# Encoder layer with mLSTM, attention, gated merge, feed-forward and final norm

A Trainium2 kernel in Tile, and a series of changes to it. Each change is traced through the code, then its result is given.

The kernel carries two groups of 512 tokens (`G = 2`) through an mLSTM mixer, eight-head attention, a gated merge, a feed-forward part and a final normalisation. Most matmul operands are split into a high and a low F32R part, and in `proj1` three matmuls per slice accumulate in a PSUM bank that VectorE or ScalarE then evacuates. The merge and feed-forward products use a seven-product block scheme (`Seven`, `Ops`, `chain`), whose operands, named in `NAMES`, are quadrants or combinations of four quadrants. Most SBUF tiles come from `Slots` pools with a fixed number of slots per tag and PSUM banks from `Banks`, while many intermediate results go through DRAM tiles. The framework generates the semaphores from data dependencies, and where `pinned[0]` is True the engine instructions also keep program order.

## The inputs

The reference program's inputs, by name, type and shape:

~~~text
x_prompt: float32 [1, 512, 1024]
x_sample: float32 [1, 512, 1024]
p_prompt: float32 [1, 1, 512, 256]
p_sample: float32 [1, 1, 512, 256]
g_mix: float32 [1, 1024]
w_in: float32 [1, 1024, 5712]
b_gate: float32 [1, 16]
conv_w: float32 [1, 5, 1024]
g_mhead: float32 [1, 1024]
w_mo: float32 [1, 1024, 1024]
g_q: float32 [1, 256]
w_uq: float32 [1, 256, 1536]
g_kv: float32 [1, 256]
w_ukv: float32 [1, 256, 2048]
w_ao: float32 [1, 1024, 1024]
w_out: float32 [1, 1024, 1024]
g_ffn: float32 [1, 1024]
w_gate: float32 [1, 1024, 2816]
w_up: float32 [1, 1024, 2816]
w_down: float32 [1, 2816, 1024]
w_ple: float32 [1, 256, 1024]
w_ple_gate: float32 [1, 1024, 1024]
g_final: float32 [1024]
~~~

## The kernel

This version passes the check below. Parts that the changes do not touch are left out, as marked.

~~~python
from contextlib import ExitStack
import concourse.bass as bass
import concourse.tile as tile
from concourse import mybir
from concourse._compat import with_exitstack
F32 = mybir.dt.float32
F32R = mybir.dt.float32r
I32 = mybir.dt.int32
AF = mybir.ActivationFunctionType
ALU = mybir.AluOpType
PSUM = bass.MemoryType.PSUM
DRAM = bass.MemoryType.DRAM
P = 128
T = 512
NB = T // P
G = 2
D = 1024
KD = D // P
MH = 4
AH = 8
FF = 2816
NF = FF // P
EPS = 1e-6
NEG = -1.0e30
MAGIC = 0x5F3759DF
FF_PARTS = [8, 8, 6]
COLS = dict(
# ... lines 28 to 30 left out
NCOL = 80
# ... lines 32 to 51 left out
FWD_OFF = [0, 4, 7, 9]
BWD_OFF = [0, 1, 3, 6]
@with_exitstack
def encoder_kernel(ctx: ExitStack, tc: tile.TileContext, a):
    nc = tc.nc
    pinned = [False]
    class Engine:
        def __init__(self, e):
            self.e = e
        def __getattr__(self, name):
            f = getattr(self.e, name)
            if not pinned[0]:
                return f
            def call(*args, **kw):
                r = f(*args, **kw)
                tc.keep_in_program_order(r)
                return r
            return call
    V, S, E, GP = (Engine(e) for e in (nc.vector, nc.scalar, nc.tensor, nc.gpsimd))
    cp = ctx.enter_context(tc.tile_pool(name="const", bufs=1))
    sm = ctx.enter_context(tc.tile_pool(name="sm", bufs=1))
    dr = ctx.enter_context(tc.tile_pool(name="dr", bufs=1, space=DRAM))
    ids = [0]
    def nm(s):
        ids[0] += 1
        return f"{s}_{ids[0]}"
    class Slots:
        def __init__(self, name, side=None, **bufs):
            self.ctx = ExitStack()
            self.pool = self.ctx.enter_context(tc.tile_pool(name=name, bufs=1, side=side, reuse_waits="tile"))
            self.bufs = bufs
        def __call__(self, tag, n, dt=F32, shape=(P, T)):
            return self.pool.tile(list(shape), dt, name=nm(n), tag=tag, bufs=self.bufs[tag])
        def close(self):
            self.ctx.close()
    WP = Slots("WP", wst=2, whi=2, wlo=2)
    EV = Slots("EV", ch=2, bk=2)
    class Banks:
        def __init__(self, name, bufs, tags):
            self.ctx = ExitStack()
            self.pool = self.ctx.enter_context(tc.tile_pool(name=name, bufs=1, space=PSUM, reuse_waits="tile"))
            self.bufs = bufs
            self.tags = {n: t for t, ns in tags.items() for n in ns.split()}
        def __call__(self, n):
            t = self.tags[n]
            return self.pool.tile([P, T], F32, name=nm(n), tag=t, bufs=self.bufs[t])
    pb = [None]
    def banks(name, bufs, **tags):
        if pb[0]:
            pb[0].ctx.close()
        pb[0] = Banks(name, bufs, tags) if name else None
    def bank(n="mm"):
        return pb[0](n)
    banks("P1", dict(mm=2, sc=2, tp=2, bc=2), mm="mm", sc="sT nm", tp="ssc tpc vtp ht", bc="bc bd rbc")
    cols = cp.tile([P, NCOL], F32, name="cols")
    nc.sync.dma_start(cols, a["cols"])
    ident = cp.tile([P, P], F32, name="ident")
    def col(name, i=0):
        o = COLS[name][0] + i
        return cols[:, o : o + 1]
    one = cp.tile([P, 1], F32, name="one")
    GP.memset(one, 1.0)
    onesr = cp.tile([P, P], F32R, name="onesr")
    GP.tensor_copy(out=onesr, in_=one.to_broadcast([P, P]))
    ones = onesr.bitcast(F32)
    first = cp.tile([P, 1], F32, name="first")
    S.activation(out=first, in_=one, func=AF.Copy, scale=one)
    rcol = [cp.tile([P, 2 * NB], F32, name=f"rcol{g}") for g in range(G)]
    hg = cp.tile([P, 8], F32, name="hg")
    V.tensor_scalar(out=hg, in0=cols[:, 24:32], scalar1=0.5, scalar2=None, op0=ALU.mult)
    def lo_of(out, src, hi, e=V):
        e.tensor_tensor(out=out, in0=src, in1=hi.bitcast(F32), op=ALU.subtract)
    def split(src, sl, tag, n, e=V):
        hi = sl(tag, n + "h", F32R)
        S.copy(hi, src)
        lo = sl(tag, n + "l", F32R)
        lo_of(lo, src, hi, e)
        return hi, lo
    def weight(src):
        n = src.shape[-1]
        st = WP("wst", "wst", F32, (P, 1024))
        nc.sync.dma_start(st[:, :n], src)
        hi = WP("whi", "whi", F32R, (P, 1024))
        S.copy(hi[:, :n], st[:, :n])
        lo = WP("wlo", "wlo", F32R, (P, 1024))
        lo_of(lo[:, :n], st[:, :n], hi[:, :n])
        return hi, lo
    last_mm = [None]
    def proj1(w, x, nk=KD, off=0, bn="mm", tok=slice(0, T), mid=None):
        whi, wlo = w
        bk = bank(bn)[:, tok]
        for k in range(nk):
            c = slice(off + k * P, off + (k + 1) * P)
            if mid and k == nk - 3:
                mid()
            hi, lo = (v[:, tok] for v in x[k])
            E.matmul(bk, whi[:, c], hi, start=k == 0, stop=False)
            E.matmul(bk, whi[:, c], lo, start=False, stop=False)
            last_mm[0] = E.matmul(bk, wlo[:, c], hi, start=False, stop=k == nk - 1)
        return bk
    def w8(name):
        return weight(a["w8"][W8[name]])
    def rsqrt(src, n, scale):
        w = 8 if n <= 8 else 32
        def tl(k, dt=F32, bufs=2):
            return sm.tile([P, w], dt, name=nm(k), tag=f"{k}{w}", bufs=1 if w != 8 or k in ("ri", "ru", "rv") else bufs)[:, :n]
# ... lines 158 to 176 left out
        return y2
    def sumsq(pc, sqs, b0=0, nb=NB):
        for i in range(nb):
            for k, q in enumerate(sqs):
                E.matmul(
                    pc[:, 2 * i : 2 * i + 2], q[:, (b0 + i) * P : (b0 + i + 1) * P], ones[:, 0:2],
                    start=k == 0, stop=k == len(sqs) - 1,
                )
    def spread(r, diag, b0=0, nb=NB):
        rh = sm.tile([P, 8], F32R, name=nm("rh"), tag="rh", bufs=2)[:, 0 : 2 * nb]
        V.tensor_copy(out=rh, in_=r)
        rl = sm.tile([P, 8], F32, name=nm("rl"), tag="rl", bufs=2)[:, 0 : 2 * nb]
# ... lines 189 to 199 left out
        return bc
    def spread_f32(r, b0=0, nb=NB, bn="rbc"):
        bc = bank(bn)
        for i in range(nb):
            E.matmul(
                bc[:, (b0 + i) * P : (b0 + i + 1) * P], r[:, 2 * i : 2 * i + 1].to_broadcast([P, P]), ident,
                start=True, stop=True,
            )
        return bc[:, b0 * P : (b0 + nb) * P]
    def rstd_bank(sqs, n, sl, keep=None, b0=0, nb=NB):
        pc = bank("ssc")
        sumsq(pc, sqs, b0, nb)
        r = rsqrt(pc[:, 0 : 2 * nb], 2 * nb, 1.0 / n)
        if keep is not None:
            V.tensor_copy(out=keep, in_=r)
        return spread(r, lambda: sl("tr", "diag", F32R), b0, nb)
    class SumSq:
        def __init__(self, sl, tag):
            self.sl, self.tag, self.sq = sl, tag, []
        def add(self, src, keep=False, tok=slice(0, T)):
            q = self.sl(self.tag, "sq")
            S.activation(out=q[:, tok], in_=src[:, tok], func=AF.Square)
            if self.sq and not keep:
                V.tensor_tensor(out=self.sq[0][:, tok], in0=self.sq[0][:, tok], in1=q[:, tok], op=ALU.add)
            else:
                self.sq.append(q)
        def rstd_bank(self, n, b0=0, nb=NB):
            return rstd_bank(self.sq, n, self.sl, None, b0, nb)
    def gsplit(src, gcol, sl, tag, n):
        hi = sl(tag, n + "h", F32R)
        S.activation(out=hi, in_=src, func=AF.Copy, scale=gcol)
        lo = sl(tag, n + "l", F32R)
        V.scalar_tensor_tensor(out=lo, in0=src, scalar=gcol, in1=hi.bitcast(F32), op0=ALU.mult, op1=ALU.subtract)
        return hi, lo
    LAT = Slots("LAT", "right", raw=8)
    H = Slots("H", h=32, rs=2)
    MC = Slots("MC", sel=2)
    X0 = Slots("X0", x=16, raw=2, tr=15)
    R = Slots("R", "right", r=12, tr=2)
    h, rs1 = [], []
    xs = [[X0("x", "x") for _ in range(KD)] for _ in range(G)]
    def norm_x(g):
        q = xs[g]
        for k in range(KD):
            S.activation(out=q[k], in_=q[k], func=AF.Square)
        for i, j in ((0, 1), (2, 3), (4, 5), (6, 7), (0, 2), (4, 6), (0, 4)):
            V.tensor_tensor(out=q[i], in0=q[i], in1=q[j], op=ALU.add)
        t = H("rs", "rs1")
        S.copy(t, rstd_bank(q[:1], D, X0, rcol[g]))
        rs1.append(t)
    def raw(bk, sl=LAT):
        t = sl("raw", "raw")
        S.copy(t, bk)
        return t
    def split_k(g, k):
        h[g].append(gsplit(xs[g][k], col("g_mix", k), H, "h", "h"))
    early = {}
    wst = WP("wst", "wst", F32, (P, 1024))
    half = [slice(0, T), slice(T, 2 * T)]
    for k in range(KD):
        nc.sync.dma_start(xs[0][k], a["x0"][k])
        if k in (0, 2):
            nc.sync.dma_start(wst[:, half[k // 2]], a["w8"][W8["gate"]][:, half[k // 2]])
    wq = WP("wst", "wst", F32, (P, 1024))
    nc.sync.dma_start(wq, a["w8"][W8["cq0"]])
    for k in range(KD):
        nc.sync.dma_start(xs[1][k], a["x1"][k])
    nc.sync.dma_start(ident, a["ident"])
    pinned[0] = True
    warm = bank("sT")
    for _ in range(WARM):
        E.matmul(warm, onesr, onesr[:, None, :].to_broadcast([P, NB, P]), start=True, stop=True)
    h += [[], []]
    whi, wlo = (WP(n, n, F32R, (P, 1024)) for n in ("whi", "wlo"))
    for k in range(KD):
        split_k(0, k)
        if k in (0, 2):
            c = half[k // 2]
            S.copy(whi[:, c], wst[:, c])
            lo_of(wlo[:, c], wst[:, c], whi[:, c])
    bk = proj1((whi, wlo), h[0])
    qhi, qlo = (WP(n, n, F32R, (P, 1024)) for n in ("whi", "wlo"))
    S.copy(qhi, wq)
    lo_of(qlo, wq, qhi)
    for k in range(4):
        split_k(1, k)
    early["gate", 0] = raw(bk, X0)
    bk = proj1((qhi, qlo), h[0])
    for k in range(4, KD):
        split_k(1, k)
    early["cq0", 0] = raw(bk)
    early["gate", 1] = raw(proj1((whi, wlo), h[1]), X0)
    early["cq0", 1] = raw(proj1((qhi, qlo), h[1]))
    pinned[0] = False
    norm_x(0)
    norm_x(1)
    def hproj(w, g, out, bk=None):
        V.tensor_tensor(out=out, in0=rs1[g], in1=proj1(w, h[g]) if bk is None else bk, op=ALU.mult)
        return out
    gsd = [dr.tile([64, T], F32, name=f"gsd{g}") for g in range(G)]
    rid = [dr.tile([16, T], F32, name=f"rid{i}") for i in range(2)]
    lfd = dr.tile([16, T], F32, name="lfd")
# ... lines 302 to 315 left out
    nmr = MC.pool.tile([P, T], F32R, name="nmr")
    mcols = [MC.pool.tile([P, 5, NB, 2, 4], F32, name=f"mcols{g}") for g in range(G)]
    identr = MC.pool.tile([P, P], F32R, name="identr")
    V.tensor_copy(out=identr, in_=ident)
    aug = MC.pool.tile([P, 2, NB, 2], F32, name="aug")
    GP.memset(aug, 0.0)
    GP.memset(aug[:, 0, :, 0:1], 1.0)
    esel = MC.pool.tile([P, 64], F32, name="esel")
    nc.sync.dma_start(esel, a["esel"])
    masks = []
    for d in range(2):
        st = R("tr", "mst")
        nc.sync.dma_start(st[:, 0:P], a["mask"][d])
        m = MC.pool.tile([P, P], F32R, name=f"mask{d}")
        V.tensor_copy(out=m, in_=st[:, 0:P])
        masks.append(m)
    def row(n):
        return R("r", n)[0:64]
    def dense(n):
        return R.pool.tile([P, 64], F32, name=n)
# ... lines 336 to 356 left out
    def flip(dst, src):
        V.tensor_copy(out=dst[0:32], in_=src[0:32])
        V.tensor_copy(out=dst[32:64], in_=src[32:64, ::-1])
# ... lines 360 to 368 left out
    A = [row(f"A{d}") for d in range(NB)]
    V.tensor_tensor(out=A[0], in0=ri, in1=b, op=ALU.subtract)
    M = row("M")
    mprev = sm.tile([64, 4], F32, name="mprev")
# ... lines 373 to 413 left out
    hzd = [[dr.tile([P, T], F32, name=f"hzd{g}_{c}") for c in range(8)] for g in range(G)]
    mst = [None] * MH
    def mlstm_proj(hd):
# ... lines 417 to 461 left out
        for g in range(G):
            (qh, ql), (kh, kl) = qk[g]
            st = []
            for j in range(NB):
# ... lines 466 to 469 left out
                E.matmul(bk, kl[:, c], qh, start=False, stop=True)
                s = M1("S", "st")
                S.activation(out=s, in_=bk, func=AF.Copy, scale=0.25 * P**-0.5)
                st.append(s)
            sts.append(st)
        to = [[None] * 2 for _ in range(G)]
        for c in range(2):
            w = w8(f"o{2 * hd + c}")
            for g in range(G):
                to[g][c] = hproj(w, g, M1("to", "to"))
                S.activation(out=to[g][c], in_=to[g][c], func=AF.Tanh, scale=0.5)
                hc = hg[:, 2 * hd + c : 2 * hd + c + 1]
                S.activation(out=to[g][c], in_=to[g][c], func=AF.Identity, scale=hc, bias=hc)
        mst[hd] = (sts, va, to)
    def mlstm_chain(hd, g):
        sts, va, to = mst[hd]
        st = sts[g]
        hm = M2("hm", "hm", F32, (P, NB, 256))
        ssq = sm.tile([P, NB], F32, name=nm("ssm"), tag="ssm", bufs=2)
        dn = sm.tile([P, 2 * NB], F32, name=nm("dn"), tag="dn", bufs=2)
        rc = sm.tile([P, 2 * NB], F32, name=nm("rc"), tag="rc", bufs=2)
        for d in range(2):
# ... lines 492 to 521 left out
            for i in range(NB):
# ... lines 523 to 542 left out
                else:
# ... lines 544 to 546 left out
                    )
                    S.activation(out=bk[:, 0:256], in_=hm[:, i, :], func=AF.Square, accum_out=ssq[:, i : i + 1])
        rs = rsqrt(ssq, NB, 1.0 / 256)
        for i in range(NB):
            V.tensor_scalar(out=hm[:, i, :], in0=hm[:, i, :], scalar1=rs[:, i : i + 1], scalar2=None, op0=ALU.mult)
        for c in range(2):
            tp = bank("ht")
            for i in range(NB):
                E.transpose(tp[:, i * P : (i + 1) * P], hm[:, i, c * P : (c + 1) * P], ident)
            zt = EV("ch", "hz")
            V.tensor_tensor(out=zt, in0=to[g][c], in1=tp, op=ALU.mult)
            nc.sync.dma_start(hzd[g][2 * hd + c], zt)
    def lat_norms():
        pairs = [(n, gn, g) for n, gn in (("ckv", "g_kv"), ("cq", "g_q")) for g in range(G)]
        pc = bank("ssc")
        for j, (n, gn, g) in enumerate(pairs):
            sq = [M1("tr", "sq") for _ in range(2)]
            for i in range(2):
                S.activation(out=sq[i], in_=early[f"{n}{i}", g], func=AF.Square)
            GP.tensor_tensor(out=sq[0], in0=sq[0], in1=sq[1], op=ALU.add)
            sumsq(pc[:, 8 * j : 8 * j + 8], sq[:1])
        ro = sm.tile([P, 32], F32, name="ro")
        for j, (n, gn, g) in enumerate(pairs):
            c = slice(8 * j, 8 * j + 8)
            V.tensor_tensor(out=ro[:, c], in0=pc[:, c], in1=rcol[g], op=ALU.mult)
            V.tensor_tensor(out=ro[:, c], in0=ro[:, c], in1=rcol[g], op=ALU.mult)
        r = rsqrt(ro, 32, 1.0 / 256)
        for j, (n, gn, g) in enumerate(pairs):
            c = slice(8 * j, 8 * j + 8)
            V.tensor_tensor(out=r[:, c], in0=r[:, c], in1=rcol[g], op=ALU.mult)
            bc = spread(r[:, c], lambda: M1("tr", "diag", F32R))
            for i in range(2):
                t = early[f"{n}{i}", g]
                V.scalar_tensor_tensor(out=t, in0=t, scalar=col(gn, i), in1=bc, op0=ALU.mult, op1=ALU.mult)
# ... lines 581 to 588 left out
    tmd = [[dr.tile([P, T], F32, name=f"tmd{g}_{c}") for c in range(KD)] for g in range(G)]
    tad = [[dr.tile([P, T], F32, name=f"tad{g}_{c}") for c in range(KD)] for g in range(G)]
    def merge_gate(name, dst, c):
        w = w8(f"{name}{c}")
        for g in range(G):
            t = hproj(w, g, EV("bk", "tg"))
            S.activation(out=t, in_=t, func=AF.Tanh, scale=0.5)
            nc.sync.dma_start(dst[g][c], t)
    bulk = [(n, d, c) for c in range(KD) for n, d in (("gm", tmd), ("ga", tad))]
    for _ in range(BULK[0]):
        merge_gate(*bulk.pop(0))
    M2.close()
    M1.close()
    MC.close()
    banks("P2", dict(mm=2, pj=1, sc=2, tp=2, av=1), mm="mm", pj="pj", sc="sc", tp="pt", av="av")
    Q = Slots("Q", tr=3, qkv=12, qst=4, p=3, ph=1, pl=1)
    QL = Slots("QL", lat=16)
    lat = {}
    for n in ("ckv", "cq"):
        lat[n] = [[split(early[f"{n}{i}", g], QL, "lat", n) for i in range(2)] for g in range(G)]
    LAT.close()
    WX = Slots("WX", "right", wst=2, s3=2, wp=1)
    vd = [[dr.tile([NB, P, T], F32, name=f"vd{g}{i}") for i in range(2)] for g in range(G)]
    for half in range(2):
        whi, wlo = weight(a["wv"][half])
        for g in range(G):
            for i in range(NB):
# ... lines 616 to 625 left out
    ozd = [[dr.tile([P, T], F32, name=f"ozd{g}_{c}") for c in range(AH)] for g in range(G)]
    cos = Q.pool.tile([P, T], F32, name="cos")
    nc.sync.dma_start(cos, a["cos"])
    sin = Q.pool.tile([P, T], F32, name="sin")
    nc.sync.dma_start(sin, a["sin"])
    def rope(src, nblk):
        n = 32 * nblk
        r = Q("tr", "rp")
        V.tensor_tensor(out=r[0:n], in0=src[0:n], in1=cos[0:n], op=ALU.mult)
        s = Q("tr", "rs")
        for i in range(nblk):
            o = i ^ 1
            V.tensor_tensor(
                out=s[32 * o : 32 * o + 32], in0=src[32 * i : 32 * i + 32], in1=sin[32 * i : 32 * i + 32], op=ALU.mult
            )
        V.tensor_tensor(out=r[0:n], in0=r[0:n], in1=s[0:n], op=ALU.add)
        return r
    kst = []
    for g in range(G):
        gs = Q("tr", "gs")
        nc.sync.dma_start(gs[0:64], gsd[g])
        r = rope(gs, 2)
        kh = Q.pool.tile([P, T], F32R, name=f"kh{g}")
        kl = Q.pool.tile([P, T], F32R, name=f"kl{g}")
# ... lines 650 to 655 left out
    qst = [[None] * 2 for _ in range(G)]
    def attn_proj(hd, g, wa):
        if hd % 2 == 0:
            r = rope(proj1(wa, lat["cq"][g], 2, 0, "pj"), 4)
            st0 = Q("qst", "qs0", F32R)
            st1 = Q("qst", "qs1", F32R)
            S.copy(st0[0:64], r[0:64])
            S.copy(st1[64:128], r[64:128])
            V.tensor_tensor(out=st0[64:128], in0=r[0:64], in1=st0[0:64].bitcast(F32), op=ALU.subtract)
            V.tensor_tensor(out=st1[0:64], in0=r[64:128], in1=st1[64:128].bitcast(F32), op=ALU.subtract)
            qst[g] = [st0, st1]
        qn = split(proj1(wa, lat["cq"][g], 2, 256, "pj"), Q, "qkv", "qn")
        kn = split(proj1(wa, lat["ckv"][g], 2, 512, "pj"), Q, "qkv", "kn")
        vt = Q("tr", "avt")
        c = hd % 4 * P
        nc.sync.dma_start(vt.rearrange("p (a b) -> p a b", a=NB), vd[g][hd // 4].rearrange("a p c -> p a c")[:, :, c : c + P])
        vn = split(vt, Q, "qkv", "vn", GP)
        return qn, kn, vn, qst[g][hd % 2]
    def attn(hd, g, ops):
        (qh, ql), (nh, nl), (vh, vl), q2 = ops
        kh, kl = kst[g]
        ph = Q("ph", "aph", F32R, (P, NB, T))
        pl = Q("pl", "apl", F32R, (P, NB, T))
        for i in range(NB):
            c = slice(i * P, (i + 1) * P)
            bk = bank("sc")
            E.matmul(bk, qh[:, c], nh, start=True, stop=False)
            E.matmul(bk, qh[:, c], nl, start=False, stop=False)
            E.matmul(bk, ql[:, c], nh, start=False, stop=False)
            E.matmul(bk, q2[:, c], kh, start=False, stop=False)
            E.matmul(bk, q2[:, c], kl, start=False, stop=True)
            mx = sm.tile([P, 4], F32, name=nm("mx"), tag="mx", bufs=4)
            V.tensor_reduce(out=mx[:, 0:1], in_=bk, axis=mybir.AxisListType.X, op=ALU.max)
            V.tensor_scalar(out=mx[:, 1:2], in0=mx[:, 0:1], scalar1=-scale, scalar2=None, op0=ALU.mult)
            p = Q("p", "p")
            S.activation(out=p, in_=bk, func=AF.Exp, bias=mx[:, 1:2], scale=scale, accum_out=mx[:, 2:3])
            V.reciprocal(out=mx[:, 3:4], in_=mx[:, 2:3])
            if i != 1:
                S.activation(out=p, in_=p, func=AF.Copy, scale=mx[:, 3:4])
            else:
                V.tensor_scalar(out=p, in0=p, scalar1=mx[:, 3:4], scalar2=None, op0=ALU.mult)
            tp = bank("pt")
            for j in range(NB):
                E.transpose(tp[:, j * P : (j + 1) * P], p[:, j * P : (j + 1) * P], ident)
            tp3 = tp.rearrange("p (a b) -> p a b", a=NB)
            S.copy(ph[:, :, c], tp3)
            lo_of(pl[:, :, c], tp3, ph[:, :, c])
        ob = bank("av")
        for j in range(NB):
            c = slice(j * P, (j + 1) * P)
            E.matmul(ob, vh[:, c], ph[:, j], start=j == 0, stop=False)
            E.matmul(ob, vl[:, c], ph[:, j], start=False, stop=False)
            E.matmul(ob, vh[:, c], pl[:, j], start=False, stop=j == NB - 1)
        o = EV("ch", "oz")
        S.copy(o, ob)
        nc.sync.dma_start(ozd[g][hd], o)
    def load(src, sl=EV, tag="bk", n="ld"):
        t = sl(tag, n)
        nc.sync.dma_start(t, src)
        return t
    late = {}
    NAMES = ("P1", "P2", "P7", "P6", "P5", "Q4", "P3")
    def op(name, n, dt):
        return (H if name in ("P1", "P2", "P7", "P6") else late["OP"])("h", n, dt)
    class Ops:
        def __init__(self, raw, tmp, sums):
            self.raw, self.tmp, self.sums = raw, tmp, sums
            self.r, self.t, self.x = {}, {}, {}
        def get(self, n, k):
            if (n, k) not in self.r:
                self.r[n, k] = self.raw({"a": 0, "b": 1, "c": 0, "d": 1}[n], k + 4 * (n in "cd"))
            return self.r[n, k]
        def part(self, name, k):
# ... lines 729 to 747 left out
            return t
        def need(self, name, ks=range(4)):
            x = self.x.setdefault(name, [])
            for k in ks:
                if len(x) == k:
                    src = self.part(name, k)
                    hi = op(name, "xh", F32R)
                    S.copy(hi, src)
                    lo = op(name, "xl", F32R)
                    lo_of(lo, src, hi)
                    x.append((hi, lo))
    wpn, wsn = [0], [0]
    def wpair():
        sl, tag = ((WP, "whi"), (WP, "wlo"), (WX, "wp"), (WP, "whi"), (WP, "wlo"))[wpn[0] % 5]
        wpn[0] += 1
        return sl(tag, "wp", F32R, (P, 1024))
    def wsplit(src):
        n, t = src.shape[-1], wpair()
        hi, lo = t[:, 0:n], t[:, n : 2 * n]
        S.copy(hi, src)
        lo_of(lo, src, hi)
        return hi, lo
    class Seven:
        def __init__(self, srcs, kh, ops, out):
            n = kh * P
            st = []
            for sl, src in zip((WP, WX) if wsn[0] % 4 < 2 else (WX, WP), srcs):
                t = sl("wst", "wst", F32, (P, 1024))
                S.dma_start(t[:, : 2 * n], src)
                st += [t[:, 0:n], t[:, n : 2 * n]]
            wsn[0] += 1
            self.st, self.n, self.kh, self.ops, self.out = st, n, kh, ops, out
            self.bk = {}
        def weights(self, name):
            n, (a11, a12, a21, a22) = self.n, self.st
            if name == "P1":
                src = a11
            elif name == "P2":
                src = a12
            elif name == "P7":
                src = WX("s3", "s3")[:, :n]
                GP.tensor_tensor(out=src, in0=a11, in1=a21, op=ALU.add)
                GP.tensor_tensor(out=a21, in0=a21, in1=a22, op=ALU.add)
            elif name == "P6":
                GP.tensor_tensor(out=a11, in0=a11, in1=a21, op=ALU.add)
                src = a11
            elif name == "P5":
                src = a21
            elif name == "Q4":
                src = a22
            else:
                GP.tensor_tensor(out=a12, in0=a12, in1=a11, op=ALU.add)
                src = a12
            return wsplit(src)
        def product(self, name):
            whi, wlo = self.weights(name)
            b, first = {"P1": ("b1", 1), "P6": ("b1", 0), "P5": ("b1", 0), "P3": ("b1", 0), "P2": ("b0", 1),
                        "P7": ("b2", 1), "Q4": ("b2", 0)}[name]
            if first:
                self.bk[b] = bank(b)
            bk = self.bk[b]
            sk = dict(skip_group_check=True)
            for k in range(self.kh):
                c = slice(k * P, (k + 1) * P)
                hi, lo = self.ops.x[name][k]
                E.matmul(bk, whi[:, c], hi, start=bool(first) and k == 0, stop=False, **sk)
                E.matmul(bk, whi[:, c], lo, start=False, stop=False, **sk)
                E.matmul(bk, wlo[:, c], hi, start=False, stop=k == self.kh - 1, **sk)
            self.out(name, self.bk)
    def chain(quads, head=False, look=4):
        order = [(0, n) for n in ("P1", "P2", "P7")]
        if head:
            order = [(0, "P1"), (0, "P2"), (1, "P1"), (1, "P2"), (0, "P7"), (0, "P6"), (0, "P5"), (0, "Q4"), (1, "P7"), (0, "P3")]
        for i in range(1 if head else 0, len(quads)):
            for n in ("P6", "+P1", "P5", "+P2", "Q4", "+P7", "P3"):
                if n[0] != "+":
                    order.append((i, n))
                elif i + 1 < len(quads):
                    order.append((i + 1, n[1:]))
        made = {}
        def make(i):
            if i not in made:
                made[i] = quads[i][1]()
        for at, (q, n) in enumerate(order):
            for i, m in order[at : at + look + 1]:
                quads[i][0].need(m)
            for i, _ in order[at : at + 2]:
                make(i)
            made[q].product(n)
    def outputs(put):
        keep = {}
        def out(name, bk):
            if name in ("P1", "P6", "P5"):
                t = late["OP"]("ev", "u")
                S.copy(t, bk["b1"])
                keep[name] = t
            if name in ("P2", "P5", "Q4"):
                t = keep[{"P2": "P1", "P5": "P5", "Q4": "P6"}[name]]
                b = bk["b0" if name == "P2" else "b2"]
                V.tensor_tensor(out=t, in0=b, in1=t, op=ALU.add if name == "P2" else ALU.subtract)
                put({"P2": (0, 0), "P5": (1, 1), "Q4": (1, 0)}[name], t)
            if name == "P3":
                put((0, 1), bk["b1"])
        return out
    evn = [0]
    def ev4(n):
        evn[0] += 1
        return EV(("ch", "bk")[evn[0] % 2], n)
    def load4(src):
        t = ev4("ld")
        nc.sync.dma_start(t, src)
        return t
    stage = [(H, "rs"), (H, "rs"), (EV, "bk"), (EV, "bk")]
    raws = [0]
    def hraw(g, k):
        raws[0] += 1
        return load(hzd[g][k], *stage[raws[0] % 4])
    hops = Ops(hraw, None, lambda n: V if n == "P7" else GP)
    hops.tmp = lambda: None
    units = [(n, [k]) for k in range(4) for n in ("P1", "P2", "P7", "P6")]
    wa = weight(a["wa"][0])
    ops = [attn_proj(0, g, wa) for g in range(G)]
    for _ in range(BULK[1]):
        merge_gate(*bulk.pop(0))
    for hd in range(AH):
        if hd < AH - 1:
            wa = weight(a["wa"][hd + 1])
        else:
            QL.close()
            X2 = Slots("X2", "right", x=16)
            hops.r, hops.t = {}, {}
            hops.raw = lambda g, k: load(hzd[g][k], X2, "x")
        for g in range(G):
            attn(hd, g, ops[g])
            if hd < AH - 1:
                ops[g] = attn_proj(hd + 1, g, wa)
            for _ in range(HOPS.get((hd, g), 0)):
                hops.need(*units.pop(0))
        for _ in range(BULK[2 + hd]):
            merge_gate(*bulk.pop(0))
    assert not bulk
    Q.close()
    late["OP"] = Slots("OP", h=24, sg=4, ev=8)
    z1d = [[dr.tile([P, T], F32, name=f"z1d{g}_{c}") for c in range(KD)] for g in range(G)]
    yr = [[None] * KD for _ in range(G)]
    banks("PF", dict(b0=2, b1=3, b2=2, sp=1), b0="b0", b1="b1", b2="b2", sp="sp")
    def put_z(c):
        def put(at, t):
            cc, g = c + 4 * at[0], at[1]
            m = load4(tmd[g][cc])
            V.scalar_tensor_tensor(out=m, in0=m, scalar=1.0, in1=t, op0=ALU.add, op1=ALU.mult)
            nc.sync.dma_start(z1d[g][cc], m)
        return put
    def put_y(c):
        def put(at, t):
            cc, g = c + 4 * at[0], at[1]
            z = load4(z1d[g][cc])
            y = load(tad[g][cc], late["OP"] if c == 0 else X2, "sg" if c == 0 else "x")
            V.scalar_tensor_tensor(out=y, in0=y, scalar=1.0, in1=t, op0=ALU.add, op1=ALU.mult)
            V.tensor_tensor(out=y, in0=y, in1=z, op=ALU.add)
            yr[g][cc] = y
        return put
    oops = Ops(lambda g, k: load(ozd[g][k], X2, "x"), lambda: late["OP"]("ev", "t"), lambda n: V)
    def pair(kind, c, ops, put):
        return ops, lambda: Seven([a["w8"][W8[f"{kind}{i}"]] for i in (c, c + 4)], 4, ops, outputs(put))
    chain([pair("mo", c, hops, put_z(c)) for c in range(4)] + [pair("ao", c, oops, put_y(c)) for c in range(4)])
    y = [[None] * KD for _ in range(G)]
    for g in range(G):
        for k in (0, 4, 1, 5, 2, 6, 3, 7):
            t = yr[g][k]
            hi = H("h", "yh", F32R)
            S.activation(out=hi, in_=t, func=AF.Copy, scale=0.5)
            lo = H("h", "yl", F32R)
            V.scalar_tensor_tensor(out=lo, in0=t, scalar=0.5, in1=hi.bitcast(F32), op0=ALU.mult, op1=ALU.subtract)
            y[g][k] = (hi, lo)
    OP = late["OP"]
    banks("P3", dict(mm=5, tp=1, bc=2), mm="mm", tp="ssc", bc="rbc")
    class Sl:
        def __call__(self, tag, n, dt=F32, shape=(P, T)):
            return OP("ev" if tag in ("ch", "tr") else "h", n, dt, shape)
    sl = Sl()
    x2 = [[None] * KD for _ in range(G)]
    ss = [SumSq(sl, "tr") for _ in range(G)]
    pc, r2, rs2 = {}, {}, {}
    def sums(g, b0=0, nb=NB):
        pc[g] = bank("ssc")
        sumsq(pc[g], ss[g].sq, b0, nb)
    def inv(g, nb=NB):
        r2[g] = rsqrt(pc[g][:, 0 : 2 * nb], 2 * nb, 1.0 / D)
    def hn(g, k):
        t = OP("h", "hn")
        V.scalar_tensor_tensor(out=t, in0=x2[g][k], scalar=col("g_ffn", k), in1=rs2[g], op0=ALU.mult, op1=ALU.mult)
        return t
    h2 = Ops(hn, lambda: OP("ev", "t"), lambda n: GP if n == "Q4" else V)
    def spread2(g):
        rs2[g] = spread_f32(r2[g])
    def out_proj(g, c, w, mid=None):
        bk = proj1(w, y[g], mid=mid)
        x = load(a[f"x{g}"][c], X2, "x", "x2")
        V.tensor_tensor(out=x, in0=x, in1=bk, op=ALU.add)
        x2[g][c] = x
        ss[g].add(x)
    for c in range(KD):
        out_proj(0, c, w8(f"out{c}"))
    pp, wple = [], []
    w = w8("out0")
# ... lines 954 to 969 left out
    emd = [[dr.tile([P, T], F32, name=f"emd{g}_{c}") for c in range(KD)] for g in range(G)]
    todo = [(c, g) for c in range(KD) for g in range(G)]
    emn = [0]
    def em_tile():
        sl_, tag = ((OP, "sg"), (EV, "ch"), (OP, "sg"), (EV, "bk"))[emn[0] % 4]
        emn[0] += 1
        return sl_(tag, "em")
    def emb(n):
        for _ in range(n):
            c, g = todo.pop(0)
            while len(wple) < min(4, c // 2 + 2):
                i = len(wple)
                wple.append(wsplit(st[i]))
            t = em_tile()
            S.copy(t, proj1(wple[c // 2], pp[g], 2, (c % 2) * 256))
            nc.sync.dma_start(emd[g][c], t)
# ... lines 986 to 992 left out
    for k in range(4):
        h2.get("b", k)
        h2.get("d", k)
        emb((3, 3, 2, 2)[k])
    assert not todo
    pinned[0] = False
    for n in ("P7", "P6", "P3", "P5", "Q4"):
        h2.need(n)
    banks("PF", dict(b0=2, b1=3, b2=2, sp=1), b0="b0", b1="b1", b2="b2", sp="sp")
    actd = {}
    sgn = [0]
    def sg_tile():
        sl_, tag = ((H, "rs"), (OP, "sg"), (EV, "ch"), (OP, "sg"), (EV, "bk"))[sgn[0] % 5]
        sgn[0] += 1
        return sl_(tag, "sg")
    def gate_up(f1, f2):
        sg, ac = {}, {}
        g_ = V if f2 == NF - 1 else GP
        def gate(at, t):
            sg[at] = sg_tile()
            S.activation(out=sg[at], in_=t, func=AF.Silu)
        def up(at, t):
# ... lines 1015 to 1017 left out
            if len(ac) == 4:
                a_, b_, c_, d_ = (ac[x] for x in ((0, 0), (0, 1), (1, 0), (1, 1)))
                t1, t3, t2, t4 = (OP("ev", "t") for _ in range(4))
                g_.tensor_tensor(out=t1, in0=a_, in1=b_, op=ALU.subtract)
                g_.tensor_tensor(out=t3, in0=b_, in1=d_, op=ALU.subtract)
                g_.tensor_tensor(out=t2, in0=t3, in1=a_, op=ALU.subtract)
                g_.tensor_tensor(out=t4, in0=t2, in1=c_, op=ALU.add)
                for n, t_ in zip(NAMES, (a_, c_, t3, t2, t1, t4, d_)):
                    actd[f1, n] = dr.tile([P, T], F32, name=nm("actd"))
                    nc.sync.dma_start(actd[f1, n], t_)
        def make(kind, put):
            return h2, lambda: Seven([a["w8"][W8[f"{kind}{f}"]] for f in (f1, f2)], 4, h2, outputs(put))
        return [make("fg", gate), make("fu", up)]
    class Loaded:
        def __init__(self, f0, nk):
            self.f0, self.nk, self.x = f0, nk, {}
        def need(self, name):
            if name not in self.x:
                self.x[name] = []
                for j in range(self.nk):
                    src = load(actd[self.f0 + j, name], OP, "ev")
                    hi = op(name, "xh", F32R)
                    S.copy(hi, src)
                    lo = op(name, "xl", F32R)
                    lo_of(lo, src, hi)
                    self.x[name].append((hi, lo))
    def add_to(c1, c2):
        def put(to, b, op=ALU.add):
            V.tensor_tensor(out=to, in0=to, in1=b, op=op)
        def out(name, bk):
# ... lines 1048 to 1061 left out
    def down(pi, f0, nk):
        ld = Loaded(f0, nk)
        return [
            (ld, lambda c=c: Seven([a[f"wd{pi}"][c], a[f"wd{pi}"][c + 1]], nk, ld, add_to(c, c + 1)))
            for c in range(0, KD, 2)
        ]
# ... lines 1068 to 1079 left out
    for c in range(KD):
        for g in range(G):
            x3[g][c] = split(x2[g][c], H, "h", "x")
    ss = [SumSq(sl, "h") for _ in range(G)]
    def halves(c):
        st = (WP, WX)[c % 2]("wst", "wst", F32, (P, 1024))
        nc.sync.dma_start(st, a["w8"][W8[f"pg{c}"]])
        return [wsplit(st[:, j * T : (j + 1) * T]) for j in range(2)]
    def proj2(ws, x, tok=slice(0, T), mid=None):
        bk = bank()[:, tok]
        for k in range(KD):
            if mid and k == 4:
                mid()
            whi, wlo = ws[k // 4]
            c = slice(k % 4 * P, k % 4 * P + P)
            hi, lo = (v[:, tok] for v in x[k])
            E.matmul(bk, whi[:, c], hi, start=k == 0, stop=False)
            E.matmul(bk, whi[:, c], lo, start=False, stop=False)
            E.matmul(bk, wlo[:, c], hi, start=False, stop=k == KD - 1)
        return bk
    def embed(c, g, bk, tok=slice(0, T), bp=None, keep=False):
        bp = load(emd[g][c], OP, "ev") if bp is None else bp
        t, x = sl("h", "pt")[:, tok], x2[g][c][:, tok]
        S.activation(out=t, in_=bk, func=AF.Tanh, scale=0.5)
        V.scalar_tensor_tensor(out=t, in0=t, scalar=1.0, in1=bp[:, tok], op0=ALU.add, op1=ALU.mult)
        V.scalar_tensor_tensor(out=x, in0=t, scalar=0.5, in1=x, op0=ALU.mult, op1=ALU.add)
        ss[g].add(x2[g][c], keep, tok)
    def finish(g, cs, b0=0, nb=NB):
        tok, n = slice(b0 * P, (b0 + nb) * P), nb * P
        per = T // n
        for c0 in range(cs[0], cs[-1] + 1, per):
            ob = sl("h", "o")
            for i in range(per):
                c = c0 + i
                V.scalar_tensor_tensor(
                    out=ob[:, i * n : (i + 1) * n], in0=x2[g][c][:, tok], scalar=col("g_final", c), in1=rs2[g],
                    op0=ALU.mult, op1=ALU.mult,
                )
            nc.sync.dma_start(
                a[f"out{g}"][c0 : c0 + per][:, :, tok].rearrange("c p t -> p c t"),
                ob.rearrange("p (c t) -> p c t", c=per),
            )
    def spread3(g, b0=0, nb=NB):
        rs2[g] = spread_f32(r2[g], b0, nb)
    for c in range(LEAD):
        w = halves(c)
        for g in range(G):
            embed(c, g, proj2(w, x3[g]))
    for c in range(LEAD, KD):
        embed(c, 0, proj2(halves(c), x3[0]))
    w = halves(LEAD)
    pinned[0] = True
    last, cs = None, list(range(LEAD, KD - 2))
    for s, c in enumerate(cs):
        nxt = halves(c + 1)
# ... lines 1135 to 1152 left out
    finish(0, [6])
    bk.append(proj2(ws[0], x3[1], toks[1]))
    embed(KD - 1, 1, bk[1], toks[0], bps[1])
    finish(0, [7])
    sums(1, 0, H0)
    inv(1, H0)
    bk.append(proj2(ws[1], x3[1], toks[1]))
    embed(KD - 2, 1, bk[2], toks[1], bps[0])
    spread3(1, 0, H0)
    first = rs2[1]
    finish(1, [0, 1], 0, H0)
    embed(KD - 1, 1, bk[3], toks[1], bps[1], True)
    finish(1, [2, 3], 0, H0)
    sums(1, H0, H0)
    inv(1, H0)
    finish(1, [4, 5], 0, H0)
    spread3(1, H0, H0)
    rs2[1], second = first, rs2[1]
    finish(1, [6, 7], 0, H0)
    rs2[1] = second
    finish(1, list(range(KD)), H0, H0)
    pinned[0] = False
    OP.close()
    H.close()
    EV.close()
    WP.close()
    X2.close()
    WX.close()
    banks(None, None)
LEAD = 2
WARM = 9
HOPS = {(4, 0): 3, (4, 1): 3, (5, 0): 3, (5, 1): 3, (6, 0): 2, (6, 1): 2}
LATN = (3, 0)
BULK = [10, 2, 1, 1, 1, 1, 0, 0, 0, 0]
def _layout(inputs):
# ... lines 1188 to 1190 left out
    def chunked(w):
        k, n = w.shape
        return np.ascontiguousarray(w.reshape(k // P, P, n // P, P).transpose(2, 1, 0, 3)).reshape(n // P, P, k)
    def tr(x):
        return np.ascontiguousarray(x.T).reshape(-1, P, T)
# ... lines 1196 to 1228 left out
    cols = np.zeros((P, NCOL), f)
    def put(name, v):
        o, n = COLS[name]
        cols[:, o : o + n] = v
# ... lines 1233 to 1252 left out
def kernel(**inputs):
# ... lines 1254 to 1258 left out
    a = {k: nc.dram_tensor(k, v.shape, F32, kind="ExternalInput").ap() for k, v in arrays.items()}
    for g in range(G):
        a[f"out{g}"] = nc.dram_tensor(f"out{g}", (KD, P, T), F32, kind="ExternalOutput").ap()
# ... lines 1262 to 1266 left out
~~~

## The check

Each version is built for the chip and then run in the instruction-level simulator with its race detector on. The run must end, and the outputs must be finite and agree with the reference within bounds. A version can fail by a data race (a PSUM bank conflict among them), a semaphore race, a deadlock, NaN or inf, wrong values, a read of memory that it has not written, or a refusal by the build. The simulator fills memory that was never written with NaN and refuses most reads of bytes that still belong to an earlier tile. Tile gives a tile its slot at its first write; tiles of one tag take their slots in the order in which the code first writes them, while other ready work may be reordered; a deadlock over slots is found when the kernel is built.

## Change 1, to the kernel above

~~~diff
--- before.py
+++ after.py
@@ -633,11 +633,15 @@
         r = Q("tr", "rp")
         V.tensor_tensor(out=r[0:n], in0=src[0:n], in1=cos[0:n], op=ALU.mult)
         s = Q("tr", "rs")
+        m = EV("ch", "rm") if nblk == 4 else None
+        if m is not None:
+            V.tensor_tensor(out=m, in0=src, in1=sin, op=ALU.mult)
         for i in range(nblk):
-            o = i ^ 1
-            V.tensor_tensor(
-                out=s[32 * o : 32 * o + 32], in0=src[32 * i : 32 * i + 32], in1=sin[32 * i : 32 * i + 32], op=ALU.mult
-            )
+            f, o = slice(32 * i, 32 * i + 32), slice(32 * (i ^ 1), 32 * (i ^ 1) + 32)
+            if m is not None:
+                nc.sync.dma_start(s[o], m[f])
+            else:
+                V.tensor_tensor(out=s[o], in0=src[f], in1=sin[f], op=ALU.mult)
         V.tensor_tensor(out=r[0:n], in0=r[0:n], in1=s[0:n], op=ALU.add)
         return r
     kst = []
~~~

For the four-block case, `rope` now forms the whole product in one EV "ch" tile `m` and moves its 32-partition blocks into `s` with four `nc.sync.dma_start` calls. Two things are to be checked: whether every block of `s` receives its swapped product before the add reads it, and whether the two "ch" slots serve `m` and attn's `o` in first-write order without a deadlock.

`src` is the [P, T] bank from `proj1(wa, lat["cq"][g], 2, 0, "pj")` and `sin` covers 128 partitions, so one VectorE multiply fills `m` with a single PSUM input. For `i` = 0, 1, 2, 3 the destination block starts at partition 32, 0, 96, 64. The four transfers write disjoint blocks and together cover `s`, each holding `src[f]` times `sin[f]`. The dependency tracking makes each transfer wait for the multiply, and the add over `s[0:n]` wait for all four. By the Trainium skill's page on DMA, a full completion increment means the data has landed, so every block is in place.

EV "ch" has two slots. `m` is last read by the four `dma_start` calls directly below it, and `o` by its store to `ozd[g][hd]`; both stand above the next "ch" request. A new `m` or `o` therefore waits only on work earlier in the code. The Q and bank slots that this work needs are requested earlier too, so no circle can close.

Verdict: it passes the check.

Result: the version passed the check.

## Change 2, to the kernel above

~~~diff
--- before.py
+++ after.py
@@ -478,8 +478,6 @@
             for g in range(G):
                 to[g][c] = hproj(w, g, M1("to", "to"))
                 S.activation(out=to[g][c], in_=to[g][c], func=AF.Tanh, scale=0.5)
-                hc = hg[:, 2 * hd + c : 2 * hd + c + 1]
-                S.activation(out=to[g][c], in_=to[g][c], func=AF.Identity, scale=hc, bias=hc)
         mst[hd] = (sts, va, to)
     def mlstm_chain(hd, g):
         sts, va, to = mst[hd]
@@ -554,7 +552,7 @@
             for i in range(NB):
                 E.transpose(tp[:, i * P : (i + 1) * P], hm[:, i, c * P : (c + 1) * P], ident)
             zt = EV("ch", "hz")
-            V.tensor_tensor(out=zt, in0=to[g][c], in1=tp, op=ALU.mult)
+            V.scalar_tensor_tensor(out=zt, in0=to[g][c], scalar=1.0, in1=tp, op0=ALU.add, op1=ALU.mult)
             nc.sync.dma_start(hzd[g][2 * hd + c], zt)
     def lat_norms():
         pairs = [(n, gn, g) for n, gn in (("ckv", "g_kv"), ("cq", "g_q")) for g in range(G)]
~~~

The ScalarE step applying `hg` as scale and bias to the tanh in `to[g][c]` is removed, and `zt` is formed as (`to[g][c]` + 1) times `tp`. Two things are to be checked: whether the `scalar_tensor_tensor` takes its operands legally, with `tp` its only PSUM tensor, and whether the factor held in `hg` still reaches what is stored in `hzd`.

`tp` comes from `bank("ht")`, `to[g][c]` is an M1 tile, `zt` is an EV tile and the scalar is the immediate 1.0. The Trainium skill's page on PSUM lets a VectorE instruction take one tensor input from PSUM, and `tp` is the only one here. The instruction is legal.

`hg` is `cols[:, 24:32]` times 0.5: eight columns, picked by `2 * hd + c`. With t = tanh(x/2) in `to[g][c]`, the deleted Identity activation formed hg·t + hg, that is hg·(1 + t), and `zt` was that times `tp`. The new line forms (1 + t)·`tp`. Neither the half nor the per-channel gain enters any added line, so each channel stored in `hzd` is 1/hg of its former value. Only a gain of exactly 2 in every channel would hide this.

`put_z` carries the mis-scaled product into `z1d`, `put_y` adds it to the attention term, and `out_proj` adds `x`. Two correctly scaled terms stand beside it, so no later normalisation cancels the factor, and both outputs have wrong values.

Verdict: it gives wrong values.

Result: the version gave wrong values.

~~~text
output 0 (1, 512, 1024): relative error 9.116e-01 (under 2e-2 is asked for); farthest at (0, 234, 344): -2.3602211475372314 for 2.1008942127227783
output 1 (1, 512, 1024): relative error 9.143e-01 (under 2e-2 is asked for); farthest at (0, 395, 91): 3.706345558166504 for -1.1746547222137451
~~~

## Change 3, to the kernel above

~~~diff
--- before.py
+++ after.py
@@ -254,14 +254,14 @@
     def split_k(g, k):
         h[g].append(gsplit(xs[g][k], col("g_mix", k), H, "h", "h"))
     early = {}
-    wst = WP("wst", "wst", F32, (P, 1024))
+    wst, wq = (WP("wst", "wst", F32, (P, 1024)) for _ in range(2))
     half = [slice(0, T), slice(T, 2 * T)]
     for k in range(KD):
         nc.sync.dma_start(xs[0][k], a["x0"][k])
         if k in (0, 2):
             nc.sync.dma_start(wst[:, half[k // 2]], a["w8"][W8["gate"]][:, half[k // 2]])
-    wq = WP("wst", "wst", F32, (P, 1024))
-    nc.sync.dma_start(wq, a["w8"][W8["cq0"]])
+        if k in (1, 3):
+            nc.sync.dma_start(wq[:, half[k // 2]], a["w8"][W8["cq0"]][:, half[k // 2]])
     for k in range(KD):
         nc.sync.dma_start(xs[1][k], a["x1"][k])
     nc.sync.dma_start(ident, a["ident"])
@@ -270,26 +270,53 @@
     for _ in range(WARM):
         E.matmul(warm, onesr, onesr[:, None, :].to_broadcast([P, NB, P]), start=True, stop=True)
     h += [[], []]
-    whi, wlo = (WP(n, n, F32R, (P, 1024)) for n in ("whi", "wlo"))
-    for k in range(KD):
+    parts = [[WP(n, n, F32R, (P, 1024)) for n in ("whi", "wlo")] for _ in range(2)]
+    def split_half(i, n):
+        (hi, lo), c, st_ = parts[i], half[n], (wst, wq)[i]
+        S.copy(hi[:, c], st_[:, c])
+        lo_of(lo[:, c], st_[:, c], hi[:, c])
+    def slices(bks, g, i, *ks):
+        for k in ks:
+            c = slice(k * P, (k + 1) * P)
+            hi, lo = h[g][k]
+            (whi, wlo), bk = parts[i], bks[i]
+            E.matmul(bk, whi[:, c], hi, start=k == 0, stop=False)
+            E.matmul(bk, whi[:, c], lo, start=False, stop=False)
+            E.matmul(bk, wlo[:, c], hi, start=False, stop=k == KD - 1)
+    bks = [bank(), bank()]
+    split_k(0, 0)
+    split_half(0, 0)
+    slices(bks, 0, 0, 0)
+    for k in (1, 2):
         split_k(0, k)
-        if k in (0, 2):
-            c = half[k // 2]
-            S.copy(whi[:, c], wst[:, c])
-            lo_of(wlo[:, c], wst[:, c], whi[:, c])
-    bk = proj1((whi, wlo), h[0])
-    qhi, qlo = (WP(n, n, F32R, (P, 1024)) for n in ("whi", "wlo"))
-    S.copy(qhi, wq)
-    lo_of(qlo, wq, qhi)
-    for k in range(4):
+        slices(bks, 0, 0, k)
+    split_half(1, 0)
+    slices(bks, 0, 1, 0, 1, 2)
+    split_k(0, 3)
+    slices(bks, 0, 0, 3)
+    slices(bks, 0, 1, 3)
+    split_half(0, 1)
+    split_k(0, 4)
+    slices(bks, 0, 0, 4)
+    split_half(1, 1)
+    slices(bks, 0, 1, 4)
+    for k in range(5, KD):
+        split_k(0, k)
+        for i in range(2):
+            slices(bks, 0, i, k)
+    for k in range(3):
         split_k(1, k)
-    early["gate", 0] = raw(bk, X0)
-    bk = proj1((qhi, qlo), h[0])
-    for k in range(4, KD):
+    early["gate", 0] = raw(bks[0], X0)
+    early["cq0", 0] = raw(bks[1])
+    bks = [bank(), bank()]
+    for i in range(2):
+        slices(bks, 1, i, 0, 1, 2)
+    for k in range(3, KD):
         split_k(1, k)
-    early["cq0", 0] = raw(bk)
-    early["gate", 1] = raw(proj1((whi, wlo), h[1]), X0)
-    early["cq0", 1] = raw(proj1((qhi, qlo), h[1]))
+        for i in range(2):
+            slices(bks, 1, i, k)
+    early["gate", 1] = raw(bks[0], X0)
+    early["cq0", 1] = raw(bks[1])
     pinned[0] = False
     norm_x(0)
     norm_x(1)
@@ -600,7 +627,7 @@
     M2.close()
     M1.close()
     MC.close()
-    banks("P2", dict(mm=2, pj=1, sc=2, tp=2, av=1), mm="mm", pj="pj", sc="sc", tp="pt", av="av")
+    banks("P2", dict(pj=2, sc=3, tp=2, av=1), pj="mm pj", sc="sc", tp="pt", av="av")
     Q = Slots("Q", tr=3, qkv=12, qst=4, p=3, ph=1, pl=1)
     QL = Slots("QL", lat=16)
     lat = {}
~~~

The opening gate and cq0 projections are interleaved slice by slice over two banks, wq is loaded earlier in halves, and phase P2 merges "mm" into "pj" and gives "sc" three banks. Two things are to be checked: whether each `slices` matmul follows, in pinned order, the splits and bank releases it needs, and whether the two "pj" banks serve both `merge_gate` and `attn_proj` without deadlock.

`split_half(i, n)` writes the columns of slices 4n to 4n+3. Gate half 0 stands above gate slice 0, cq0 half 0 above cq0 slices 0 to 2, and each half 1 above that weight's slice 4; every `split_k(g, k)` stands above the slices reading `h[g][k]`. The two groups fill separate "mm" banks, so `start` in one cannot clear the other's bits. ScalarE's pinned order is `split_k(1, 0..2)`, both `raw` copies, then `split_k(1, 3..7)`. The copies wait only for matmuls whose inputs come earlier, and the second `bks` wait only for those copies. This order completes.

P2 asks for 2 + 3 + 2 + 1 = 8 banks, which is all of PSUM. A `merge_gate` bank ends at one VectorE multiply, and an `attn_proj` bank at the rope multiplies or its `split`, each above the next request. Those readers need EV "bk" slots, which the store in `merge_gate` frees, or Q slots. The 12 "qkv" slots hold two sets of six, and `attn_proj(hd + 1, g, wa)` reuses the set last read by `attn(hd, g, ops[g])` above it, which asks only for "sc", "tp" and "av" banks. Every wait points upward, so nothing deadlocks.

Verdict: it passes the check.

Result: the version passed the check.

## Change 4, to the kernel above

~~~diff
--- before.py
+++ after.py
@@ -768,39 +768,56 @@
         lo_of(lo, src, hi)
         return hi, lo
     class Seven:
-        def __init__(self, srcs, kh, ops, out):
+        def __init__(self, srcs, kh, ops, out, ahead=None, adds=lambda name: GP):
             n = kh * P
-            st = []
-            for sl, src in zip((WP, WX) if wsn[0] % 4 < 2 else (WX, WP), srcs):
-                t = sl("wst", "wst", F32, (P, 1024))
-                S.dma_start(t[:, : 2 * n], src)
-                st += [t[:, 0:n], t[:, n : 2 * n]]
+            self.n, self.kh, self.ops, self.out, self.adds = n, kh, ops, out, adds
+            self.st, self.bk, self.last, self.w = [], {}, None, {}
+            if ahead:
+                self.last = srcs[1]
+                for i in range(2):
+                    t = ahead()
+                    S.dma_start(t[:, :n], srcs[0][:, i * n : i * n + n])
+                    self.st.append(t[:, :n])
+            else:
+                for sl, src in zip((WP, WX) if wsn[0] % 4 < 2 else (WX, WP), srcs):
+                    self.fetch(sl, src)
             wsn[0] += 1
-            self.st, self.n, self.kh, self.ops, self.out = st, n, kh, ops, out
-            self.bk = {}
+        def fetch(self, sl, src):
+            n = self.n
+            t = sl("wst", "wst", F32, (P, 1024))
+            S.dma_start(t[:, : 2 * n], src)
+            self.st += [t[:, 0:n], t[:, n : 2 * n]]
         def weights(self, name):
-            n, (a11, a12, a21, a22) = self.n, self.st
+            if self.last is not None and name == "P7":
+                self.fetch(WX, self.last)
+            n, (a11, a12) = self.n, self.st[:2]
+            add = self.adds(name).tensor_tensor
             if name == "P1":
-                src = a11
-            elif name == "P2":
-                src = a12
-            elif name == "P7":
+                return wsplit(a11)
+            if name == "P2":
+                return wsplit(a12)
+            a21, a22 = self.st[2:]
+            if name == "P7":
                 src = WX("s3", "s3")[:, :n]
-                GP.tensor_tensor(out=src, in0=a11, in1=a21, op=ALU.add)
-                GP.tensor_tensor(out=a21, in0=a21, in1=a22, op=ALU.add)
+                add(out=src, in0=a11, in1=a21, op=ALU.add)
+                add(out=a21, in0=a21, in1=a22, op=ALU.add)
             elif name == "P6":
-                GP.tensor_tensor(out=a11, in0=a11, in1=a21, op=ALU.add)
+                add(out=a11, in0=a11, in1=a21, op=ALU.add)
                 src = a11
             elif name == "P5":
                 src = a21
             elif name == "Q4":
                 src = a22
             else:
-                GP.tensor_tensor(out=a12, in0=a12, in1=a11, op=ALU.add)
+                add(out=a12, in0=a12, in1=a11, op=ALU.add)
                 src = a12
             return wsplit(src)
+        def prep(self, name):
+            if name not in self.w:
+                self.w[name] = self.weights(name)
+            return self.w[name]
         def product(self, name):
-            whi, wlo = self.weights(name)
+            whi, wlo = self.prep(name)
             b, first = {"P1": ("b1", 1), "P6": ("b1", 0), "P5": ("b1", 0), "P3": ("b1", 0), "P2": ("b0", 1),
                         "P7": ("b2", 1), "Q4": ("b2", 0)}[name]
             if first:
@@ -817,22 +834,25 @@
     def chain(quads, head=False, look=4):
         order = [(0, n) for n in ("P1", "P2", "P7")]
         if head:
-            order = [(0, "P1"), (0, "P2"), (1, "P1"), (1, "P2"), (0, "P7"), (0, "P6"), (0, "P5"), (0, "Q4"), (1, "P7"), (0, "P3")]
+            order = [(i, n) for i in range(3) for n in ("P1", "P2")]
+            order += [(0, "P7"), (0, "P6"), (0, "P5"), (0, "Q4"), (1, "P7"), (0, "P3")]
         for i in range(1 if head else 0, len(quads)):
             for n in ("P6", "+P1", "P5", "+P2", "Q4", "+P7", "P3"):
                 if n[0] != "+":
                     order.append((i, n))
-                elif i + 1 < len(quads):
+                elif i + 1 < len(quads) and (i + 1, n[1:]) not in order:
                     order.append((i + 1, n[1:]))
         made = {}
         def make(i):
             if i not in made:
                 made[i] = quads[i][1]()
         for at, (q, n) in enumerate(order):
+            for i, m in order[at : at + 2]:
+                make(i)
+                if head:
+                    made[i].prep(m)
             for i, m in order[at : at + look + 1]:
                 quads[i][0].need(m)
-            for i, _ in order[at : at + 2]:
-                make(i)
             made[q].product(n)
     def outputs(put):
         keep = {}
@@ -938,7 +958,7 @@
         t = OP("h", "hn")
         V.scalar_tensor_tensor(out=t, in0=x2[g][k], scalar=col("g_ffn", k), in1=rs2[g], op0=ALU.mult, op1=ALU.mult)
         return t
-    h2 = Ops(hn, lambda: OP("ev", "t"), lambda n: GP if n == "Q4" else V)
+    h2 = Ops(hn, lambda: OP("ev", "t"), lambda n: V)
     def spread2(g):
         rs2[g] = spread_f32(r2[g])
     def out_proj(g, c, w, mid=None):
@@ -996,8 +1016,6 @@
         emb((3, 3, 2, 2)[k])
     assert not todo
     pinned[0] = False
-    for n in ("P7", "P6", "P3", "P5", "Q4"):
-        h2.need(n)
     banks("PF", dict(b0=2, b1=3, b2=2, sp=1), b0="b0", b1="b1", b2="b2", sp="sp")
     actd = {}
     sgn = [0]
@@ -1026,7 +1044,13 @@
                     actd[f1, n] = dr.tile([P, T], F32, name=nm("actd"))
                     nc.sync.dma_start(actd[f1, n], t_)
         def make(kind, put):
-            return h2, lambda: Seven([a["w8"][W8[f"{kind}{f}"]] for f in (f1, f2)], 4, h2, outputs(put))
+            srcs = [a["w8"][W8[f"{kind}{f}"]] for f in (f1, f2)]
+            more = {}
+            if f1 == 0:
+                more = dict(adds=lambda name: V if name == "P6" else GP)
+            if f1 == 1 and kind == "fg":
+                more = dict(ahead=lambda: OP("sg", "wa"))
+            return h2, lambda: Seven(srcs, 4, h2, outputs(put), **more)
         return [make("fg", gate), make("fu", up)]
     class Loaded:
         def __init__(self, f0, nk):
@@ -1088,7 +1112,7 @@
     def proj2(ws, x, tok=slice(0, T), mid=None):
         bk = bank()[:, tok]
         for k in range(KD):
-            if mid and k == 4:
+            if mid and k == 6:
                 mid()
             whi, wlo = ws[k // 4]
             c = slice(k % 4 * P, k % 4 * P + P)
~~~

The feed-forward chain starts three quads' P1 and P2 first, prepares weights one product ahead, stages some in OP "sg" tiles, makes `h2` operands inside `chain`, and moves some sums and `mid`. Two things are to be checked: whether the 24 OP "h" slots serve `hn` tiles and operands in the new `need` order, and whether weight tiles keep their contents until their last use under `prep` and `ahead`.

In the head `order`, P5 has index 8, Q4 index 9 and P3 index 11. With the default `look=4`, `need` makes P5's operands at `at` = 4, Q4's at 5 and P3's at 7. `op` places these names in OP "h": 3 × 4 pairs, 24 tiles for 24 slots. `hn` puts its sources in the same tag. The scheme is printed in `zip(NAMES, (a_, c_, t3, t2, t1, t4, d_))`: P3 takes quadrant d itself, so its `src` is an `hn` tile.

At P3's k = 3 the tag holds 16 tiles of P5 and Q4, six of P3, the new `xh` and the source: 24. `lo_of(lo, src, hi)` must write `xl`, a 25th. The operands stay live for quad 0's later products and for quad 1, while the source is freed only by this same `lo_of`. `xl` waits for a slot that its own write would free. Quad 0's P3 product never runs, its "b1" bank stays open, and the build finds a deadlock.

Under `prep` each name is split once, in `order`, so `a11` and `a12` are split before P6 and P3 add into them. The weights hold.

Verdict: it deadlocks.

Result: the version deadlocked.

~~~text
DeadlockException: Deadlock detected!
Tile wp_2105_11322 (needed by I-11323, InstTensorCopy from kernel.py::767) is waiting for a slot of tag 'wp' of pool 'WX' (bufs=1); all of that tag's slots are held by wp_2094_11229.
Tile xl_2086_11171 (needed by I-11172, InstTensorTensor from kernel.py::123) is waiting for a slot of tag 'h' of pool 'OP' (bufs=24); all of that tag's slots are held by hn_2010_10899, xh_2054_11061, xh_2056_11066, xh_2058_11071, xh_2060_11076, xh_2066_11102, xh_2068_11107, xh_2070_11112, xh_2072_11117, xh_2079_11157, xh_2081_11161, xh_2083_11165, xh_2085_11169, xl_2055_11063, xl_2057_11068, xl_2059_11073, xl_2061_11078, xl_2067_11104, xl_2069_11109, xl_2071_11114, xl_2073_11119, xl_2080_11159, xl_2082_11163, xl_2084_11167.
[cut]
~~~

## Change 5, to the kernel above

~~~diff
--- before.py
+++ after.py
@@ -875,14 +875,12 @@
         else:
             QL.close()
             X2 = Slots("X2", "right", x=16)
-            hops.r, hops.t = {}, {}
-            hops.raw = lambda g, k: load(hzd[g][k], X2, "x")
+            for n in ("P1", "P2", "P7"):
+                hops.need(n)
         for g in range(G):
             attn(hd, g, ops[g])
             if hd < AH - 1:
                 ops[g] = attn_proj(hd + 1, g, wa)
-            for _ in range(HOPS.get((hd, g), 0)):
-                hops.need(*units.pop(0))
         for _ in range(BULK[2 + hd]):
             merge_gate(*bulk.pop(0))
     assert not bulk
@@ -907,7 +905,7 @@
             V.tensor_tensor(out=y, in0=y, in1=z, op=ALU.add)
             yr[g][cc] = y
         return put
-    oops = Ops(lambda g, k: load(ozd[g][k], X2, "x"), lambda: late["OP"]("ev", "t"), lambda n: V)
+    oops = Ops(lambda g, k: load(ozd[g][k], X2, "x"), lambda: late["OP"]("ev", "t"), lambda n: V if n == "P7" else GP)
     def pair(kind, c, ops, put):
         return ops, lambda: Seven([a["w8"][W8[f"{kind}{i}"]] for i in (c, c + 4)], 4, ops, outputs(put))
     chain([pair("mo", c, hops, put_z(c)) for c in range(4)] + [pair("ao", c, oops, put_y(c)) for c in range(4)])
~~~

The `hops` operands P1, P2 and P7 are now made together at the last head through the original `hraw` instead of in per-k units, and `oops` sums other than P7 move to GpSimd. Two things are to be checked: whether tiles cached in `hops.r` can keep their "rs" and "bk" slots until their last read, and whether the moved `oops` sums read and write only SBUF.

`hops.raw` stays `hraw`, which walks `stage` with `raws[0]` starting at 1: two slots of H "rs" and two of EV "bk". `get` caches each load in `hops.r`, and the lines that emptied it are deleted. The operands follow `zip(NAMES, (a_, c_, t3, t2, t1, t4, d_))`: P1 is a, P2 is c, P7 is b - d, P6 is b - d - a, P5 is a - b. `hops.need("P1")` loads a0 into "rs", a1 and a2 into "bk", a3 into "rs". All four slots are full, and P6 and P5 still have to read these tiles.

`need("P2")` then asks "rs" for c0 and "bk" for c1. They wait for the a tiles to be released; the a tiles wait for sums that read b; the b loads belong to `need("P7")` and are first written behind c0 to c3 in the same tags. So c waits on a, a on b, and b on c: a deadlock, behind which `chain` starves.

The `oops` sums use X2 sources and OP "ev" temporaries. Both come from `Slots`, whose pools are SBUF, so GpSimd can reach them.

Verdict: it deadlocks.

Result: the version deadlocked.

~~~text
DeadlockException: Deadlock detected!
Tile wst_1546_8759 (needed by I-8760, InstDMACopy from kernel.py::776) is waiting for a slot of tag 'wst' of pool 'WX' (bufs=2); all of that tag's slots are held by wst_1492_8501, wst_1519_8603.
Tile ld_1415_8199 (needed by I-8200, InstDMACopy from kernel.py::714) is waiting for a slot of tag 'rs' of pool 'H' (bufs=2); all of that tag's slots are held by ld_1403_8175, ld_1412_8193.
Tile ld_1418_8205 (needed by I-8206, InstDMACopy from kernel.py::714) is waiting for a slot of tag 'bk' of pool 'EV' (bufs=2); all of that tag's slots are held by ld_1406_8181, ld_1409_8187.
Tile wp_1539_8700 (needed by I-8701, InstTensorCopy from kernel.py::767) is waiting for a slot of tag 'wp' of pool 'WX' (bufs=1); all of that tag's slots are held by wp_1508_8565.
[cut]
~~~

## Change 6, on top of change 1

~~~diff
--- before.py
+++ after.py
@@ -879,14 +879,12 @@
         else:
             QL.close()
             X2 = Slots("X2", "right", x=16)
-            hops.r, hops.t = {}, {}
-            hops.raw = lambda g, k: load(hzd[g][k], X2, "x")
+            for n in ("P1", "P2", "P7"):
+                hops.need(n)
         for g in range(G):
             attn(hd, g, ops[g])
             if hd < AH - 1:
                 ops[g] = attn_proj(hd + 1, g, wa)
-            for _ in range(HOPS.get((hd, g), 0)):
-                hops.need(*units.pop(0))
         for _ in range(BULK[2 + hd]):
             merge_gate(*bulk.pop(0))
     assert not bulk
@@ -911,7 +909,7 @@
             V.tensor_tensor(out=y, in0=y, in1=z, op=ALU.add)
             yr[g][cc] = y
         return put
-    oops = Ops(lambda g, k: load(ozd[g][k], X2, "x"), lambda: late["OP"]("ev", "t"), lambda n: V)
+    oops = Ops(lambda g, k: load(ozd[g][k], X2, "x"), lambda: late["OP"]("ev", "t"), lambda n: V if n == "P7" else GP)
     def pair(kind, c, ops, put):
         return ops, lambda: Seven([a["w8"][W8[f"{kind}{i}"]] for i in (c, c + 4)], 4, ops, outputs(put))
     chain([pair("mo", c, hops, put_z(c)) for c in range(4)] + [pair("ao", c, oops, put_y(c)) for c in range(4)])
~~~

With `rope` moving blocks by DMA, the per-k `hops.need` units give way to P1, P2 and P7 made whole at the last head with `hops.raw` left as `hraw`, and most `oops` sums go to GpSimd. Two things are to be checked: whether the `oops` sums keep their operands and "ev" temporaries valid on GpSimd, and whether the four `stage` slots can hold every `hops.r` tile still to be read.

`oops` takes its sources from X2 "x" and its temporaries from OP "ev", both `Slots` pools in SBUF. For `oops` the diff changes only the lambda that picks the engine, so its sums keep their tiles and tags, and the generated semaphores order GpSimd against the other engines. These sums stay valid.

`stage` offers H "rs" with two slots and EV "bk" with two; `m` in `rope` uses "ch" and takes none of them. By `zip(NAMES, (a_, c_, t3, t2, t1, t4, d_))`, P1 is quadrant a, P2 is c, P7 is b - d, P6 is b - d - a and P5 is a - b. At the last head `need("P1")` loads a0 to a3 and fills all four slots. `hops.r` is no longer emptied, so P6 and P5 read those same tiles later.

`need("P2")` requests "rs" for c0 and "bk" for c1, which wait for an a tile to be freed. The a tiles wait for the P6 and P5 sums, and these need b. The b loads, in `need("P7")`, come after c0 to c3 in the two tags. Sixteen quadrant tiles face four slots, and the circle a, b, c deadlocks.

Verdict: it deadlocks.

Result: the version deadlocked.

~~~text
DeadlockException: Deadlock detected!
Tile wst_1554_8775 (needed by I-8776, InstDMACopy from kernel.py::780) is waiting for a slot of tag 'wst' of pool 'WX' (bufs=2); all of that tag's slots are held by wst_1500_8517, wst_1527_8619.
Tile ld_1423_8215 (needed by I-8216, InstDMACopy from kernel.py::718) is waiting for a slot of tag 'rs' of pool 'H' (bufs=2); all of that tag's slots are held by ld_1411_8191, ld_1420_8209.
Tile ld_1426_8221 (needed by I-8222, InstDMACopy from kernel.py::718) is waiting for a slot of tag 'bk' of pool 'EV' (bufs=2); all of that tag's slots are held by ld_1414_8197, ld_1417_8203.
Tile wp_1547_8716 (needed by I-8717, InstTensorCopy from kernel.py::771) is waiting for a slot of tag 'wp' of pool 'WX' (bufs=1); all of that tag's slots are held by wp_1516_8581.
[cut]
~~~
